# Driving the precomputed down-projection weight sums from the up-projection's store points instead of from a tick counter

A Trainium2 kernel in Tile, reviewed for correctness before it was run.

## The reference

~~~python
import jax, jax.numpy as jnp
from jax import lax
import numpy as np
D_MODEL = 1024
BATCH = 1
SEQ = 1024
DEPTH = 2
CHUNK = 64
POOL_WINDOWS = (2, 4, 8, 16)
POOL_GROUPS = len(POOL_WINDOWS)
D_POOL = D_MODEL // 2
POOL_GW = D_POOL // POOL_GROUPS
D_CONV = D_MODEL // 2
CONV_WIDTH = 31
D_IN_EVEN = D_POOL + 2 * D_CONV
D_MIX_EVEN = D_POOL + D_CONV
SGU_LEN = 2 * CHUNK
SGU_HEADS = 4
D_SGU = D_MODEL
SGU_HD = D_SGU // SGU_HEADS
D_FF = 2816
FFN_CONV_WIDTH = 3
N_EVEN = (DEPTH + 1) // 2
N_ODD = DEPTH // 2
EPS = 1e-6
kernel_name = "pool_conformer_sgu_convffn_hybrid"
def rms_norm(x, g):
    xf = x.astype(jnp.float32)
    y = xf * lax.rsqrt(jnp.mean(xf * xf, axis=-1, keepdims=True) + EPS)
    return (y * g.astype(jnp.float32)).astype(x.dtype)
def layer_norm(x, g, b):
    xf = x.astype(jnp.float32)
    mu = jnp.mean(xf, axis=-1, keepdims=True)
    xc = xf - mu
    var = jnp.mean(xc * xc, axis=-1, keepdims=True)
    y = xc * lax.rsqrt(var + EPS) * g.astype(jnp.float32) + b.astype(jnp.float32)
    return y.astype(x.dtype)
def causal_dwconv(x, w, b):
    k, c = w.shape
    y = lax.conv_general_dilated(
        x, w.astype(x.dtype)[:, None, :], window_strides=(1,), padding=[(k - 1, 0)],
        dimension_numbers=("NWC", "WIO", "NWC"), feature_group_count=c)
    return y + b.astype(x.dtype)
def multiscale_pool_residual(u):
    s = u.shape[1]
    uf = u.astype(jnp.float32)
    cs = jnp.pad(jnp.cumsum(uf, axis=1), ((0, 0), (1, 0), (0, 0), (0, 0)))
    pos = jnp.arange(s)
    outs = []
    for g, w in enumerate(POOL_WINDOWS):
        c = cs[:, :, g]
        lower = jnp.pad(c, ((0, 0), (w - 1, 0), (0, 0)))[:, :s]
        cnt = jnp.minimum(pos + 1, w).astype(jnp.float32)[None, :, None]
        outs.append((c[:, 1:] - lower) / cnt)
    pooled = jnp.stack(outs, axis=2)
    return (pooled - uf).astype(u.dtype)
def pool_conv_mixer(h, w_in, pool_w, pool_scale, conv_w, conv_b, cn_g, cn_b, w_out):
    bsz, s, _ = h.shape
    z = h @ w_in
    za = z[..., :D_POOL]
    zb_val = z[..., D_POOL:D_POOL + D_CONV]
    zb_gate = z[..., D_POOL + D_CONV:]
    pa = multiscale_pool_residual(za.reshape(bsz, s, POOL_GROUPS, POOL_GW))
    ya = jnp.einsum("bsgc,gcd->bsgd", pa, pool_w).reshape(bsz, s, D_POOL) * pool_scale
    gl = zb_val * jax.nn.sigmoid(zb_gate)
    yb = jax.nn.silu(layer_norm(causal_dwconv(gl, conv_w, conv_b), cn_g, cn_b))
    return jnp.concatenate([ya, yb], axis=-1) @ w_out
def sgu_mixer(h, w_in, vn_g, vn_b, w_s, b_s, w_out):
    bsz, s, _ = h.shape
    z = jax.nn.gelu(h @ w_in, approximate=False)
    u, v = jnp.split(z, 2, axis=-1)
    v = layer_norm(v, vn_g, vn_b)
    n = s // SGU_LEN
    v = v.reshape(bsz, n, SGU_LEN, SGU_HEADS, SGU_HD)
    mask = jnp.tril(jnp.ones((SGU_LEN, SGU_LEN), dtype=bool))
    ws = jnp.where(mask[None], w_s, jnp.zeros_like(w_s)).astype(v.dtype)
    sv = jnp.einsum("hqp,bnphd->bnqhd", ws, v) + b_s.T.astype(v.dtype)[None, None, :, :, None]
    return (u * sv.reshape(bsz, s, D_SGU)) @ w_out
def conv_ffn(h, w_up, conv_w, conv_b, w_down):
    z = causal_dwconv(h @ w_up, conv_w, conv_b)
    a, g = jnp.split(z, 2, axis=-1)
    return (jax.nn.silu(g) * a) @ w_down
def setup_inputs(seed: int = 0) -> dict:
    key = jax.random.key(seed)
    ks = iter(jax.random.split(key, 32))
    def nrm(shape, scale):
        return jax.random.normal(next(ks), shape, jnp.float32) * scale
    def gain(shape):
        return 1.0 + nrm(shape, 0.02)
    return {
        "x": nrm((BATCH, SEQ, D_MODEL), 1.0),
        "ev_w_in": nrm((N_EVEN, D_MODEL, D_IN_EVEN), D_MODEL ** -0.5),
        "ev_pool_w": nrm((N_EVEN, POOL_GROUPS, POOL_GW, POOL_GW), POOL_GW ** -0.5),
        "ev_pool_scale": gain((N_EVEN, D_POOL)),
        "ev_conv_w": nrm((N_EVEN, CONV_WIDTH, D_CONV), CONV_WIDTH ** -0.5),
        "ev_conv_b": nrm((N_EVEN, D_CONV), 0.02),
        "ev_cn_g": gain((N_EVEN, D_CONV)),
        "ev_cn_b": nrm((N_EVEN, D_CONV), 0.02),
        "ev_w_out": nrm((N_EVEN, D_MIX_EVEN, D_MODEL), D_MIX_EVEN ** -0.5),
        "od_w_in": nrm((N_ODD, D_MODEL, 2 * D_SGU), D_MODEL ** -0.5),
        "od_vn_g": gain((N_ODD, D_SGU)),
        "od_vn_b": nrm((N_ODD, D_SGU), 0.02),
        "od_w_s": nrm((N_ODD, SGU_HEADS, SGU_LEN, SGU_LEN), SGU_LEN ** -0.5),
        "od_b_s": nrm((N_ODD, SGU_HEADS, SGU_LEN), 0.02),
        "od_w_out": nrm((N_ODD, D_SGU, D_MODEL), D_SGU ** -0.5),
        "ffn_w_up": nrm((DEPTH, D_MODEL, 2 * D_FF), D_MODEL ** -0.5),
        "ffn_conv_w": nrm((DEPTH, FFN_CONV_WIDTH, 2 * D_FF), FFN_CONV_WIDTH ** -0.5),
        "ffn_conv_b": nrm((DEPTH, 2 * D_FF), 0.02),
        "ffn_w_down": nrm((DEPTH, D_FF, D_MODEL), D_FF ** -0.5),
        "mix_norm_g": gain((DEPTH, D_MODEL)),
        "ffn_norm_g": gain((DEPTH, D_MODEL)),
        "final_norm_g": gain((D_MODEL,)),
    }
def reference(x, ev_w_in, ev_pool_w, ev_pool_scale, ev_conv_w, ev_conv_b, ev_cn_g, ev_cn_b,
              ev_w_out, od_w_in, od_vn_g, od_vn_b, od_w_s, od_b_s, od_w_out,
              ffn_w_up, ffn_conv_w, ffn_conv_b, ffn_w_down,
              mix_norm_g, ffn_norm_g, final_norm_g):
    for l in range(DEPTH):
        h = rms_norm(x, mix_norm_g[l])
        i = l // 2
        if l % 2 == 0:
            x = x + pool_conv_mixer(h, ev_w_in[i], ev_pool_w[i], ev_pool_scale[i],
                                    ev_conv_w[i], ev_conv_b[i], ev_cn_g[i], ev_cn_b[i],
                                    ev_w_out[i])
        else:
            x = x + sgu_mixer(h, od_w_in[i], od_vn_g[i], od_vn_b[i], od_w_s[i], od_b_s[i],
                              od_w_out[i])
        x = x + conv_ffn(rms_norm(x, ffn_norm_g[l]), ffn_w_up[l], ffn_conv_w[l],
                         ffn_conv_b[l], ffn_w_down[l])
    return rms_norm(x, final_norm_g)
_first_inputs = setup_inputs
def setup_inputs(seed=0):
    import zlib
    import numpy as np
    out = dict(_first_inputs(seed))
    spreads = {}
    factors = {'ev_pool_scale': 4.755,
     'ev_conv_b': 3.378,
     'ev_cn_g': 5.334,
     'ev_cn_b': 6.501,
     'od_vn_g': 8.0,
     'od_vn_b': 8.0,
     'od_b_s': 5.919,
     'ffn_conv_b': 3.22,
     'mix_norm_g': 3.075,
     'ffn_norm_g': 3.156,
     'final_norm_g': 2.753}
    for name, (base, spread) in spreads.items():
        noise = np.random.default_rng([zlib.crc32(name.encode()), seed]).standard_normal(out[name].shape)
        drawn = base * np.exp(spread * noise) if base else spread * noise
        out[name] = __import__('jax').numpy.asarray(drawn.astype(out[name].dtype))
    for name, factor in factors.items():
        out[name] = (out[name] * factor).astype(out[name].dtype)
    return out
_drawn_inputs = setup_inputs
def setup_inputs(seed=0):
    import zlib
    import numpy as np
    out = dict(_drawn_inputs(seed))
    spreads = {}
    factors = {'ev_cn_g': 16.396,
     'ev_cn_b': 14.254,
     'od_vn_g': 42.027,
     'od_vn_b': 41.798,
     'od_b_s': 31.504,
     'final_norm_g': 20.642,
     'ev_pool_scale': 3.537,
     'ffn_conv_b': 3.458,
     'ffn_norm_g': 3.464}
    for name, (base, spread) in spreads.items():
        noise = np.random.default_rng([zlib.crc32(name.encode()), seed]).standard_normal(out[name].shape)
        drawn = base * np.exp(spread * noise) if base else spread * noise
        out[name] = __import__('jax').numpy.asarray(drawn.astype(out[name].dtype))
    for name, factor in factors.items():
        out[name] = (out[name] * factor).astype(out[name].dtype)
    return out
~~~

## The kernel before

This version passed the check below.

Parts that the change does not touch are left out, as marked.

~~~python
from contextlib import ExitStack, contextmanager, nullcontext
import numpy as np
import concourse.bass as bass
import concourse.tile as tile
from concourse import mybir
from concourse._compat import with_exitstack
from concourse.masks import make_identity
F32 = mybir.dt.float32
F32R = mybir.dt.float32r
BF16 = mybir.dt.bfloat16
AF = mybir.ActivationFunctionType
ALU = mybir.AluOpType
PSUM = bass.MemoryType.PSUM
P = 128
D = 1024
S = 1024
HS = S // 2
KT = D // P
DP = 512
WINDOWS = (2, 4, 8, 16)
CW = 31
DFF = 2816
NF = DFF // P
NB = 2
PAD = 32
NSIDE = (9, 6, 8, 12)
BUFS = {"wr": 2, "wh": 4}
FFN_BUFS = {"hl": 4, "raw": 2, "z": 3}
LEAD = 6
LN0 = (36, 10, 4)
LN1 = (8, 10, 5)
WARM = 9
N0LAG = (20, 33)
NORM_LAG = ((8, 10), (6, 5))
SUM_STEPS = 22
EPS = 1e-6
COLS = {}
_n = 0
for _name, _w in (
    ("mix_g", 2 * KT),
    ("ffn_g", 2 * KT),
    ("fin_g", KT),
    ("pool_scale", 4),
    ("conv_w", 4 * CW),
    ("conv_b", 4),
    ("cn_g", 4),
    ("cn_b", 4),
    ("vn_g", KT),
    ("vn_b", KT),
    ("fconv_w", 2 * 3 * 2 * NF),
    ("fconv_b", 2 * 2 * NF),
):
    COLS[_name] = _n
    _n += _w
NCOLS = _n
@with_exitstack
def trunk_kernel(ctx: ExitStack, tc: tile.TileContext, a: dict, out: bass.AP):
    nc = tc.nc
    xT, cols_d = a["xT"], a["cols"]
    const = ctx.enter_context(tc.tile_pool(name="const", bufs=1))
    xpool = ctx.enter_context(tc.tile_pool(name="xpool", bufs=1))
    actp = ctx.enter_context(tc.tile_pool(name="actp", bufs=28))
    npool = ctx.enter_context(tc.tile_pool(name="npool", bufs=2))
    tiny = ctx.enter_context(tc.tile_pool(name="tiny", bufs=2))
    weights = {t: ctx.enter_context(tc.tile_pool(name=t, bufs=n)) for t, n in BUFS.items()}
    now = {"turn": {}, "spare": None}
    @contextmanager
    def stage(name, psum):
        with (
            tc.tile_pool(name=name, bufs=1, reuse_waits="tile") as mp,
            tc.tile_pool(name=f"ps_{name}", bufs=psum, space=PSUM, reuse_waits="tile") as pp,
        ):
            now.update(mp=mp, pp=pp, spare=None)
            yield mp
    def buf(tag, shape, dtype, name):
        return weights[tag].tile(shape, dtype, tag=tag, name=name)
    def ffn_buf(tag, dtype, name, own=None):
        if own is None and tag != "z":
            own = now["turn"][tag] = not now["turn"].get(tag, False)
        if own is False:
            return buf({"raw": "wr", "hl": "wh"}[tag], [P, 2, HS], dtype, name)
        return now["mp"].tile([P, 2, HS], dtype, tag=tag, name=name, bufs=FFN_BUFS[tag])
    def sooner(n):
        return tc.high_priority(offset=n)
    def ps(name):
        if now["spare"]:
            return bank(now["spare"], name)
        return now["pp"].tile([P, HS], F32, tag="pp", name=name)
    def ps2(name):
        return [ps(f"{name}_{h}") for h in range(2)]
    def width(h):
        return HS if h < 2 else HS // 2
    def half(h):
        lo = h * HS if h < 2 else HS + (h - 2) * HS // 2
        return slice(lo, lo + width(h))
    pend = []
    def later(n, fn):
        pend.append([n, fn])
    def tick(n=1):
        for p in pend:
            p[0] -= n
        while True:
            due = [p for p in pend if p[0] <= 0]
            if not due:
# ... lines 105 to 107 left out
    zero = const.tile([P, HS], BF16, name="zero")
    nc.vector.memset(zero, 0.0)
    ident = const.tile([P, P], F32, name="ident")
    make_identity(nc, ident)
    ones = const.tile([P, 1], F32, name="ones")
    nc.vector.memset(ones, 1.0)
    mean_c = const.tile([P, 1], F32, name="mean_c")
    nc.vector.memset(mean_c, 1.0 / DP)
    mhalf = const.tile([P, 4], F32, name="mhalf")
    nc.vector.memset(mhalf, -0.5)
    inv_cnt = const.tile([P, 16], F32, name="inv_cnt")
    for t in range(16):
        nc.gpsimd.memset(inv_cnt[:, t : t + 1], 1.0 / (t + 1))
    table = const.tile([P, 1], F32, name="table")
    nc.scalar.activation(table, ones, AF.Sigmoid)
    g0 = const.tile([P, KT], F32, name="g0")
    nc.scalar.dma_start(g0, cols_d[:, COLS["mix_g"] : COLS["mix_g"] + KT])
    cols = const.tile([P, NCOLS], F32, name="cols")
    def col(name, i):
        c = COLS[name] + i
        return cols[:, c : c + 1]
    def split(src, H, L, leng=None):
        made = nc.scalar.copy(H, src)
        (leng or nc.gpsimd).tensor_tensor(L, src, H.bitcast(F32), op=ALU.subtract)
        return made
    def load_split(src_ap, shape, name, leng=None):
        raw = buf("wr", shape, F32, f"r_{name}")
        nc.sync.dma_start(raw, src_ap)
        H, L = [buf("wh", shape, F32R, f"{i}_{name}") for i in "HL"]
        split(raw, H, L, leng)
        return H, L
    def wtile(w_d, name, leng=None):
        return load_split(w_d, [P, KT, P], name, leng=leng)
    def mm3(outs, wH, wL, xs, first, last):
# ... lines 142 to 155 left out
    def gemm_pair(Ws, act, name):
        pts = [[None, None] for _ in range(2)]
        for h in range(2):
            for i in range(2):
# ... lines 160 to 172 left out
    def rstd(st, n, scale, name):
        v = tiny.tile([P, n], F32, tag="v", name=f"v_{name}")
        nc.vector.tensor_scalar(v, st[:, :n], scale, EPS, op0=ALU.mult, op1=ALU.add)
        r = tiny.tile([P, n], F32, tag="r", name=f"r_{name}")
# ... lines 177 to 190 left out
    x = [xpool.tile([P, S], F32, name=f"x{k}") for k in range(KT)]
    class Norm:
# ... lines 193 to 195 left out
        def feed(self, k, h, eng=nc.vector):
            n = f"{self.name}{k}{h}"
            acc = self.acc[h]
            sq = self.pool.tile([P, width(h)], F32, tag=self.tags[eng in acc], name=f"sq_{n}", bufs=2)
            nc.scalar.activation(sq, x[k][:, half(h)], AF.Square)
            if eng in acc:
                eng.tensor_tensor(acc[eng], acc[eng], sq, op=ALU.add)
            else:
                acc[eng] = sq
        def apply(self, h, fn, d0, d1):
            n = f"{self.name}{h}"
            def stats():
                st = ps(f"st_{n}")
                token_sums(st, list(self.acc[h].values()))
                with sooner(300):
                    r = rstd(st, width(h) // P, 1.0 / D, n)
                later(d1, lambda: fn(h, bcast(r, n)))
            later(d0, stats)
        def to(self, act, pace):
            def fn(h, rb):
                def one(k):
                    hf = npool.tile([P, HS], F32, tag="hf", name=f"hf_{self.name}{k}{h}", bufs=3)
# ... lines 218 to 220 left out
                    H, L = act_half(act, k, h)
                    split(hf, H, L, nc.vector if k % 2 == 0 else nc.gpsimd)
                for k in range(KT):
                    later(pace[h] * k, lambda k=k: one(k))
            return fn
    def new_act(n):
        return [[None, None] for _ in range(n)]
    def act_half(act, k, h):
        t = actp.tile([P, 2, HS], F32R, tag="act", name=f"act{k}{h}")
        act[k][h] = [t[:, i] for i in range(2)]
        return act[k][h]
    def out_proj(w_d, act, nxt, fin, name, order=range(KT)):
        for h in range(2):
            for m in range(KT):
                W = wtile(w_d[m], f"{name}{m}_{h}")
# ... lines 236 to 241 left out
    def put_set(sets, p, src, leng):
        t = actp.tile([P, 2, HS], F32R, tag="act", name="set")
        nc.scalar.copy(t[:, 0], src)
        leng.tensor_tensor(t[:, 1], src, t[:, 0].bitcast(F32), op=ALU.subtract)
        sets[p].append((t[:, 0], t[:, 1]))
    def new_sets():
        return {p: [] for p in range(1, 8)}
    def hf_tile(name):
        return npool.tile([P, HS], F32, tag="hf", name=name, bufs=3)
# ... lines 251 to 254 left out
    def bank(tag, name):
        return now["pq"].tile([P, HS], F32, tag=tag, name=name)
    class Quad:
        def __init__(self, name, load, sets, evict):
            self.name, self.sets, self.evict = name, sets, evict
            self.load, self.a, self.sums = load, None, None
        def blocks(self, own=None):
            if self.a is None:
                self.a = self.load(own)
            return self.a
        def parts(self, src, name, own=None):
            t = ffn_buf("hl", F32R, f"w{name}_{self.name}", own)
            H, L = [t[:, i].rearrange("p (k c) -> p k c", c=P) for i in range(2)]
# ... lines 268 to 270 left out
        def operand(self, p):
            a11, a12, a21, a22 = self.blocks()
            if p == 5:
                s = ffn_buf("hl", F32, f"S_{self.name}")
                self.sums = [s[:, i].rearrange("p (k c) -> p k c", c=P) for i in range(2)]
                s1, s2 = self.sums
                nc.gpsimd.tensor_tensor(s1, a21, a22, op=ALU.add)
                nc.gpsimd.tensor_tensor(s2, s1, a11, op=ALU.subtract)
            if p == 7:
                s3, s4 = self.sums
                nc.gpsimd.tensor_tensor(s3, a11, a21, op=ALU.subtract)
                nc.gpsimd.tensor_tensor(s4, a12, s4, op=ALU.subtract)
            src = {1: a11, 2: a12, 4: a22}[p] if p in (1, 2, 4) else self.sums[{5: 0, 6: 1, 7: 0, 3: 1}[p]]
            return self.parts(src, p)
        def product(self, W, B, o, start):
# ... lines 286 to 291 left out
                now["primed"][tag] = now["primed"].get(tag, 0) + 1
                nc.tensor.matmul(o, zero[:, :P], zero, start=True, stop=True)
            nc.scalar.copy(o, src)
            return o
        def step(self, p):
            W, B = self.operand(p), self.sets[p]
            if p == 1:
                self.qa = bank("qa", f"qa_{self.name}")
                self.product(W, B, self.qa, True)
                self.qb = self.copy_on("qb", self.qa)
            elif p == 5:
                self.qe = bank("qe", f"qe_{self.name}")
                self.product(W, B, self.qe, True)
                self.s5 = hf_tile(f"s5_{self.name}")
                nc.scalar.copy(self.s5, self.qe)
            elif p == 6:
                self.product(W, B, self.qb, False)
                nc.vector.tensor_tensor(self.qe, self.qb, self.s5, op=ALU.add)
            elif p == 2:
                self.product(W, B, self.qa, False)
                self.evict(0, 0, self.qa)
            elif p == 7:
                self.product(W, B, self.qb, False)
                c22 = ps(f"c22_{self.name}")
                nc.vector.tensor_tensor(c22, self.qb, self.s5, op=ALU.add)
                self.evict(1, 1, c22)
            elif p == 3:
                self.product(W, B, self.qe, False)
                self.evict(0, 1, self.qe)
            else:
                self.product(W, B, self.qb, False)
                self.evict(1, 0, self.qb)
        def ready(self, own):
            with sooner(1000 if own else 0):
                a = self.blocks(own)
                self.W = {i: self.parts(a[i], f"e{i}", own) for i in (0, 2, 1, 3)}
        def early(self):
            W, o = self.W, [None, None]
            self.on = [None, None]
            for part in range(2):
                o[part] = bank("qa", f"qa_{self.name}")
                self.product(W[2 * part], self.sets[1], o[part], True)
                with sooner(200):
                    self.on[part] = self.copy_on(("qb", "qe")[part], o[part])
            for part in range(2):
                self.product(W[2 * part + 1], self.sets[2], o[part], False)
                with sooner(200):
                    self.evict(part, 0, o[part])
        def late(self):
            for part in range(2):
                for i, p in enumerate((5, 3)):
                    self.product(self.W[2 * part + i], self.sets[p], self.on[part], False)
                with sooner(200):
                    self.evict(part, 1, self.on[part])
    def run_quads(quads, n_early, then):
        for i, q in enumerate(quads[:n_early]):
            q.ready(i == 0)
        for q in quads[:n_early]:
            q.early()
        for q in quads[:n_early]:
            q.late()
        later(SUM_STEPS, then)
        n = len(quads)
        order = [(n_early, 1), (n_early, 5)]
        for i in range(n_early, n):
            order += [(i, 6), (i, 2), (i + 1, 1), (i, 7), (i, 3), (i + 1, 5), (i, 4)]
        for i, p in order:
            if i < n:
                quads[i].step(p)
    def first_sets(nxt, sets):
        b0, b1 = [], []
        n = nxt.name
        def minus(eng, o, one, two):
            eng.tensor_tensor(o, one, two, op=ALU.subtract)
        def others(k):
            last = k == 3
            b12, b22 = b1[k][:, 0], b1[k][:, 1]
            t1, b21 = b0[k][:, 0], b0[k][:, 1]
            minus(nc.vector, t1, b22, t1)
            put_set(sets, 6, t1, nc.vector)
            t4 = hf_tile(f"t4_{n}") if last else b21
            minus(nc.gpsimd, t4, b21, t1)
            put_set(sets, 4, t4, nc.gpsimd)
            t3 = hf_tile(f"t3_{n}") if last else b12
            minus(nc.gpsimd, t3, b22, b12)
            put_set(sets, 7, t3, nc.vector)
        def fn(h, rb):
            def norm(k, o):
                nc.vector.scalar_tensor_tensor(
                    o, x[k][:, half(h)], col(nxt.g, nxt.off + k), rb, op0=ALU.mult, op1=ALU.mult
                )
            for k in range(4):
                b = actp.tile([P, 2, HS], F32, tag="act", name=f"b{h}_{n}{k}")
                (b1 if h else b0).append(b)
                for i in range(2):
                    norm(k + 4 * i, b[:, i])
                if h == 0:
                    for i in range(2):
                        put_set(sets, 1 + i, b[:, i], (nc.vector, nc.gpsimd)[i])
                else:
                    put_set(sets, 3, b[:, 1], nc.gpsimd)
                    t1 = b0[k][:, 0]
                    minus(nc.vector, t1, b[:, 0], t1)
                    put_set(sets, 5, t1, nc.vector)
                    later(14 + 6 * k, lambda k=k: others(k))
        return fn
    NP = NF // 2
    EARLY = 2
    def up(layer, sets, hid_d, sums_d):
        stores = []
        def load(j):
            def fn(own=None):
                raws = []
                for part in range(2):
                    r = ffn_buf("raw", F32, f"r_u{layer}_{part}_{j}", own)
                    r = r.rearrange("p i (k c) -> p (i k) c", c=P)
                    nc.sync.dma_start(r, a["w_up"][layer, part * NF + j])
                    raws.append(r)
                return raws[0][:, :4], raws[0][:, 4:], raws[1][:, :4], raws[1][:, 4:]
            return fn
        def evict(j):
            z, edge, done, kept = [None, None], [None, None], [], []
            def new_z(part):
                if part == 1 and j == EARLY - 1:
                    return [
                        npool.tile([P, HS], F32, tag="sq", name=f"z{part}{h}_{layer}_{j}", bufs=2) for h in range(2)
                    ]
                t = ffn_buf("z", F32, f"z{part}_{layer}_{j}")
                return [t[:, h] for h in range(2)] + [t]
            def fn(part, h, src):
                f = part * NF + j
                w = [col("fconv_w", (layer * 3 + i) * 2 * NF + f) for i in range(3)]
                b = col("fconv_b", layer * 2 * NF + f)
                if z[part] is None:
                    z[part] = new_z(part)
                o = z[part][h]
                nc.scalar.activation(o, src, AF.Identity, bias=b, scale=w[2])
                for s in (1, 2):
                    nc.vector.scalar_tensor_tensor(
                        o[:, s:], src[:, : HS - s], w[2 - s], o[:, s:], op0=ALU.mult, op1=ALU.add
                    )
                done.append((part, h))
                if h == 0:
                    edge[part] = src[:, HS - 2 :]
                    if (part, 1) not in done:
                        if not kept:
                            kept.append(tiny.tile([P, 2, 2], F32, tag="edge", name=f"edge{layer}_{j}", bufs=3))
                        e = kept[0][:, part]
                        nc.scalar.copy(e, edge[part])
                        edge[part] = e
                if (part, 0) in done and (part, 1) in done:
                    o, e = z[part][1], edge[part]
                    for i, c, t in ((0, 1, 1), (0, 0, 0), (1, 1, 0)):
                        oc = o[:, i : i + 1]
                        nc.scalar.activation(oc, e[:, c : c + 1], AF.Identity, bias=oc, scale=w[t])
                if len(done) == 4:
                    for h in range(2):
                        sg = ps(f"sg{layer}_{j}{h}")
                        on_act = nc.scalar.activation(sg, z[1][h], AF.Sigmoid)
                        nc.vector.tensor_tensor(sg, z[1][h], sg, op=ALU.mult)
                        on_dve = nc.vector.tensor_tensor(z[0][h], z[0][h], sg, op=ALU.mult)
                    now["gate"] = on_act.ins, on_dve.ins
                    def store():
                        nc.sync.dma_start(hid_d[j // 2][:, j % 2], z[0][2])
                    if j < NF - 2:
                        store()
                    else:
                        stores.append(store)
            return fn
        run_quads(
            [Quad(f"u{layer}_{j}", load(j), sets, evict(j)) for j in range(NF)],
            EARLY,
            lambda: weight_sums(layer, sums_d),
        )
        return stores
    CHUNKS = 2 * NP
    def weight_sums(layer, sums_d):
        w = a["w_down"][layer]
        def loads(n):
            i, cs = n // 2, slice(n % 2 * 2 * P, (n % 2 + 1) * 2 * P)
            ts = []
            for c, tag in enumerate(("acc", "sq")):
                t = npool.tile([P, 2, 2 * P], F32, tag=tag, name=f"ws{c}_{layer}_{n}", bufs=2)
                nc.sync.dma_start(t, w[:, c, i, :, cs].rearrange("r p c -> p r c"))
                ts.append(t)
            def sums():
                (a11, a21), (a12, a22) = [[t[:, r] for r in range(2)] for t in ts]
                tt(nc.vector, a22, a21, a22, ALU.add)
                tt(nc.vector, a21, a11, a21)
                tt(nc.vector, a11, a22, a11)
                tt(nc.vector, a12, a12, a11)
                for t, d in zip(ts, sums_d):
                    nc.sync.dma_start(d[i // 2][:, :, i % 2, cs], t)
            return sums
        def go(n, sums=None):
            if sums:
                sums()
            if n < CHUNKS:
                made = loads(n)
                later(SUM_STEPS, lambda: go(n + 1, made))
        go(0)
    def tt(eng, o, one, two, op=ALU.subtract):
        eng.tensor_tensor(o, one, two, op=op)
    def down(layer, hid_d, sums_d, nxt, fin, stores):
        A, B = [[None] * 4 for _ in range(2)]
        one, two_, raws = {}, {}, {}
        n_raw = [0]
        def hidden(i, h):
            d = one if h else two_
            if i not in d:
                t = actp.tile([P, 2, HS], F32, tag="act", name=f"hid{h}_{layer}_{i}")
                nc.sync.dma_start(t, hid_d[i][:, :, h])
                d[i] = [t[:, 0], t[:, 1]]
            return d[i]
        def operand_w(p, i):
            if i % 2 == 0:
                n = min(2, NP - i)
                own = n_raw[0] % 3 == 0 if n_raw[0] >= 6 else None
                t = ffn_buf("z" if own else "raw", F32, f"d{p}_{layer}_{i}")
                n_raw[0] += 1
                if p in (1, 2, 4):
                    r, c = {1: (0, 0), 2: (0, 1), 4: (1, 1)}[p]
                    src = a["w_down"][layer, r, c, i : i + n].rearrange("i p c -> p i c")
                else:
                    k, r = {6: (0, 0), 7: (0, 1), 3: (1, 0), 5: (1, 1)}[p]
                    src = sums_d[k][i // 2][:, r, :n]
                made = nc.sync.dma_start(t[:, :n], src)
                if stores and i == 2:
                    with tc.issue_after(made.ins):
                        while stores:
                            stores.pop(0)()
                raws[p] = t
            src = raws[p][:, i % 2]
            t = ffn_buf("hl", F32R, f"w{p}_{layer}_{i}")
            nc.scalar.copy(t[:, 0], src)
            tt(nc.gpsimd, t[:, 1], src, t[:, 0].bitcast(F32))
            return t[:, 0], t[:, 1]
        def operand(p, i):
            b11, b21 = hidden(i, 1)
            b12, b22 = hidden(i, 0) if p not in (1, 2) else (None, None)
            if p == 5:
                tt(nc.vector, b11, b12, b11)
            elif p == 6:
                tt(nc.vector, b11, b22, b11)
            elif p == 7:
                tt(nc.vector, b12, b22, b12)
            elif p == 4:
                tt(nc.vector, b21, b21, b11)
            src = {1: b11, 5: b11, 6: b11, 3: b22, 7: b12, 2: b21, 4: b21}[p]
            s = {p: []}
            put_set(s, p, src, nc.vector)
            return s[p][0]
        def product(q, O, W, X, first, last):
            c = slice(q * P, (q + 1) * P)
            matmul3(O[q], W[0][:, c], W[1][:, c], *X, first, last)
            tick()
        def step(p, i):
            O, first = {2: (B, True), 1: (A, True), 5: (B, True), 6: (A, False), 3: (B, False), 7: (A, False)}[p]
            first = first and i == 0
            with ExitStack() as order:
                if p == 1 or (p == 2 and i >= 3):
                    for ins in now["gate"]:
                        order.enter_context(tc.issue_after(ins))
                W, X = operand_w(p, i), operand(p, i)
            for q in range(4):
                if first:
                    tag = (("qb", "qb", "pp", "pp"), ("qe", "qe", "qa", "qa"))[O is B][q]
                    O[q] = ps(f"p{p}_{layer}_{q}") if tag == "pp" else bank(tag, f"p{p}_{layer}_{q}")
                product(q, O, W, X, first, i == NP - 1)
        def take(O, q, part, h, final=False):
            m = 2 * q + part
            xs = x[m][:, half(h)]
            with sooner(100):
                nc.vector.tensor_tensor(xs, O[q], xs, op=ALU.add)
                if final:
# ... lines 567 to 570 left out
        def two(p, r, lag, after_p, after_r):
# ... lines 572 to 578 left out
            after_r()
        two(2, 1, 3, lambda: takes(B, 0, 1), lambda: takes(A, 0, 1))
        two(5, 6, 2, lambda: takes(B, 1, 0), lambda: takes(A, 0, 0))
        two(3, 7, 2, lambda: takes(B, 0, 0, True), lambda: takes(A, 1, 0, True))
        now["spare"] = "qe"
        nxt.apply(0, fin, 5, 8)
        tail = NP - 3
        ops = []
        for i in range(NP):
            ops.append((operand_w(4, i), operand(4, i)))
            if i == 3:
                for q in range(4):
# ... lines 591 to 599 left out
    def ffn(layer, sets, nxt, fin):
        hid_d = [tc.dram_tile([P, 2, 2, HS], F32, name=f"hid{layer}_{i}") for i in range(NP)]
        sums_d = [
            [tc.dram_tile([P, 2, 2, HS], F32, name=f"sums{layer}_{k}_{i}") for i in range((NP + 1) // 2)]
            for k in range(2)
        ]
        with (
            tc.tile_pool(name=f"pq{layer}", bufs=2, space=PSUM, reuse_waits="tile") as pq,
            stage(f"ffn{layer}", 2),
        ):
            now.update(pq=pq, primed={})
            stores = up(layer, sets, hid_d, sums_d)
            down(layer, hid_d, sums_d, nxt, fin, stores)
            while pend and layer == NB - 1:
                tick()
    with stage("mix0", 8) as mp:
        pw = mp.tile([P, 4, P], F32, name="pw")
        gl = [mp.tile([P, PAD + S], F32, name=f"gl{c}") for c in range(4)]
        for c in range(4):
            nc.gpsimd.memset(gl[c][:, :PAD], 0.0)
        y = [[None, None] for _ in range(4)]
        def conv(c, h, acc):
            def src(k):
# ... lines 623 to 627 left out
            nc.scalar.activation(acc, src(CW - 1), AF.Identity, bias=col("conv_b", c), scale=w(CW - 1))
            side = None
            for k in range(NSIDE[c]):
                pr = mp.tile([P, HS], F32, tag="pr" if k else "side", name=f"pr{n}_{k}", bufs=2)
                nc.scalar.activation(pr, src(k), AF.Copy, scale=w(k))
                if side is None:
                    side = pr
                else:
                    nc.gpsimd.tensor_tensor(side, side, pr, op=ALU.add)
            for k in range(CW - 2, NSIDE[c] - 1, -1):
                yield nc.vector.scalar_tensor_tensor(acc, src(k), w(k), acc, op0=ALU.mult, op1=ALU.add)
            if h == 0:
                y[c][0] = mp.tile([P, HS], F32, tag="y", name=f"y{c}0", bufs=4)
            else:
                y[c][1] = gl[c][:, PAD + HS :]
            nc.vector.tensor_tensor(y[c][h], acc, side, op=ALU.add)
        def convs(a_, b_, lead=0):
            runs = [conv(*i, ps("pc%d%d" % i)) for i in (a_, b_)]
            for step in range(lead):
                ins = next(runs[0])
            with tc.issue_after(ins.ins) if lead else nullcontext():
                while runs:
                    runs = [r for r in runs if next(r, None) is not None]
        n0 = [Norm("mix_g", 0, "n0"), Norm("mix_g", 0, "n0", mp, ("side", "pr"))]
        h0 = new_act(KT)
        rb = [mp.tile([P, HS], F32, tag="y", name=f"rb{h}", bufs=4) for h in range(2)]
# ... lines 654 to 657 left out
        for h in range(2):
            src = a["ev_in"][4 + 4 * h]
            raw = buf("wr", [P, KT, P], F32, f"r_first{h}")
            W = [buf("wh", [P, KT, P], F32R, f"{i}_first{h}") for i in "HL"]
            first.append(W)
            step = 4 if h else 2
            for lo in range(0, KT, step):
                ks = slice(lo, lo + step)
                nc.sync.dma_start(raw[:, ks], src[:, ks])
                last_split = split(raw[:, ks], W[0][:, ks], W[1][:, ks], nc.vector)
                if not h:
                    for k in range(lo, lo + step):
                        nc.sync.dma_start(x[k][:, half(0)], xT[k * P : (k + 1) * P, half(0)])
            if h:
                for k in range(KT):
                    nc.sync.dma_start(x[k][:, half(1)], xT[k * P : (k + 1) * P, half(1)])
        nc.scalar.dma_start(cols, cols_d)
        nc.sync.dma_start(pw, a["pool_w"].rearrange("g c d -> c g d"))
        for h in range(2):
            for k in range(KT):
                xk, g = x[k][:, half(h)], g0[:, k : k + 1]
                H, L = act_half(h0, k, h)
                made = nc.scalar.activation(H, xk, AF.Copy, scale=g)
                nc.vector.scalar_tensor_tensor(L, xk, g, H.bitcast(F32), op0=ALU.mult, op1=ALU.subtract)
        p0 = []
# ... lines 683 to 686 left out
        for h in range(2):
            with tc.issue_after((made if h else last_split).ins):
                for k in range(KT):
                    n0[h].feed(k, h, nc.gpsimd if k % 2 and not h else nc.vector)
            n0[h].apply(h, have_rb, N0LAG[h], 3)
        def w_in(f):
            return wtile(a["ev_in"][f], f"win{f}")
        def glu(c, pv, pg):
            for h in range(2):
                g = gl[c][:, PAD + h * HS : PAD + (h + 1) * HS]
                nc.vector.tensor_tensor(g, pg[h], rb[h], op=ALU.mult)
                nc.scalar.activation(g, g, AF.Sigmoid)
                (nc.gpsimd if c else nc.vector).tensor_tensor(g, g, rb[h], op=ALU.mult)
                nc.vector.tensor_tensor(g, pv[h], g, op=ALU.mult)
        def val_gate(c):
            pv, pg = [gemm(w_in(f), h0, f"vg{f}") for f in (4 + c, 8 + c)]
            glu(c, pv, pg)
        ya = [None] * 4
        def pool_group(g, delay):
            w = WINDOWS[g]
            n = HS + 16
            pz = gemm(w_in(g), h0, f"za{g}")
            pa = actp.tile([P, S], F32, tag="act", name=f"pa{g}")
            for h in range(2):
                u = npool.tile([P, n], F32, tag="hf", name=f"u{g}{h}", bufs=3)
                if h == 0:
                    nc.gpsimd.memset(u[:, :16], 0.0)
                else:
                    nc.vector.tensor_tensor(u[:, :16], pz[0][:, HS - 16 :], rb[0][:, HS - 16 :], op=ALU.mult)
                nc.vector.tensor_tensor(u[:, 16:], pz[h], rb[h], op=ALU.mult)
                s, width = u, 1
                while width < w:
                    t = npool.tile([P, n], F32, tag="acc", name=f"s{g}{h}_{width}")
# ... lines 720 to 728 left out
            def mix():
# ... lines 730 to 732 left out
                H, L = [actp.tile([P, S], F32R, tag="act", name=f"ya{i}{g}") for i in "HL"]
                sc = col("pool_scale", g)
                ya[g] = [(H[:, half(h)], L[:, half(h)]) for h in range(2)]
                for p, (H, L) in zip(pt, ya[g]):
                    nc.scalar.activation(H, p, AF.Copy, scale=sc)
                    nc.vector.scalar_tensor_tensor(L, p, sc, H.bitcast(F32), op0=ALU.mult, op1=ALU.subtract)
            later(delay, mix)
        yb = new_act(4)
        def ln(h, d):
            acc = None
            def center():
                nonlocal acc
# ... lines 745 to 747 left out
                for c in range(4):
                    nc.vector.tensor_tensor(y[c][h], y[c][h], mb, op=ALU.subtract)
                    if c == 0:
                        acc = npool.tile([P, HS], F32, tag="acc", name=f"lacc{h}")
                        nc.scalar.activation(acc, y[c][h], AF.Square)
                    else:
                        sq = npool.tile([P, HS], F32, tag="sq", name=f"lsq{c}{h}", bufs=2)
                        nc.scalar.activation(sq, y[c][h], AF.Square)
                        nc.vector.tensor_tensor(acc, acc, sq, op=ALU.add)
                later(d[1], var)
            def var():
                st = ps(f"st_ln{h}")
                token_sums(st, [acc])
                r = rstd(st, 4, 1.0 / DP, f"ln{h}")
                later(d[2], lambda: swish(r))
            def swish(r):
                rb = bcast(r, f"ln{h}")
                for c in range(4):
# ... lines 766 to 768 left out
                    sg = npool.tile([P, HS], F32, tag="hf", name=f"ysg{c}{h}", bufs=3)
                    nc.scalar.activation(sg, yt, AF.Sigmoid, bias=b)
                    nc.vector.scalar_tensor_tensor(yt, yt, b, sg, op0=ALU.add, op1=ALU.mult)
                    H, L = act_half(yb, c, h)
                    split(yt, H, L, nc.vector if c % 2 == 0 else nc.gpsimd)
            later(d[0], center)
        n1 = Norm("ffn_g", 0, "n1")
        h1 = new_sets()
# ... lines 777 to 780 left out
        def out_ya():
            for m in range(KT):
                if m % 2 == 0:
                    W = wout(m, slice(0, 4), f"evoa{m}")
# ... lines 785 to 789 left out
        def out_yb(h):
            for m in range(KT):
                if m % 2 == 0:
                    W = wout(m, slice(4, 8), f"evob{m}{h}")
# ... lines 794 to 820 left out
    with stage("mix1", 8) as mp:
        bias = mp.tile([P, KT, P], F32, name="bias")
        ws = mp.tile([P, 4, P], F32, name="ws")
        def spatial_weights():
            bs = buf("wr", [P, 4, P], F32, "bs")
            nc.sync.dma_start(ws, a["wsT"])
            nc.sync.dma_start(bs, a["b_s"].partition_broadcast(P))
            nc.gpsimd.affine_select(
                out=ws, in_=ws, pattern=[[0, 4], [1, P]], compare_op=ALU.is_ge, fill=0.0, base=0,
# ... lines 830 to 841 left out
        def evict_u(j, pt):
            ut = actp.tile([P, S], F32, tag="act", name=f"ut{j}")
            for h in range(2):
                nc.scalar.activation(ut[:, half(h)], pt[h], AF.Gelu)
            u.append(ut)
        Ws = [wtile(a["od_u"][j], f"odu{j}") for j in range(2)]
        for j, pt in enumerate(gemm_pair(Ws, h2, "odu")):
            evict_u(j, pt)
        later(8, spatial_weights)
        for j in range(2, KT):
            evict_u(j, gemm(wtile(a["od_u"][j], f"odu{j}"), h2, f"odu{j}"))
        v = [[None, None] for _ in range(2)]
        def gate_in(h):
            for ch in range(2):
                pts = [ps(f"pv{h}{ch}_{i}") for i in range(4)]
                for k2 in range(4):
                    src = a["od_in"][k2 * 2 * P : (k2 + 1) * 2 * P, D + ch * HS : D + (ch + 1) * HS]
                    H, L = load_split(src.rearrange("(k p) c -> p k c", p=P), [P, 2, HS], f"wv{h}{ch}{k2}")
# ... lines 860 to 869 left out
                vt = mp.tile([P, 4, HS], F32, tag="v", name=f"v{h}{ch}", bufs=3)
# ... lines 871 to 873 left out
            st = tiny.tile([P, 4, 2, 6], F32, tag="bst", name=f"bst{h}", bufs=1)
            mv = tiny.tile([P, 4, 2], F32, tag="bmv", name=f"bmv{h}", bufs=1)
# ... lines 876 to 879 left out
            ve = tiny.tile([P, 4], F32, tag="v", name=f"ve{h}")
            nc.vector.tensor_scalar(ve, mv[:, :, 1], 1.0, EPS, op0=ALU.mult, op1=ALU.add)
            vr = tiny.tile([P, 4], F32, tag="r", name=f"vr{h}")
# ... lines 883 to 890 left out
        def spatial(h, j):
# ... lines 892 to 901 left out
            H, L = act_half(uv, j, h)
            split(ut, H, L, nc.vector if j % 2 == 0 else nc.gpsimd)
        gate_in(0)
        for j in range(KT):
            later(28 + 4 * j, lambda j=j: spatial(0, j))
        gate_in(1)
        tick(1000)
        for j in range(KT):
            later(28 + 4 * j, lambda j=j: spatial(1, j))
        n3 = Norm("ffn_g", KT, "n3")
        h3 = new_sets()
        out_proj(a["od_out"], uv, n3, first_sets(n3, h3), "odo")
    n4 = Norm("fin_g", 0, "n4")
    def final(h, rb):
        def store(k):
            xk = x[k][:, half(h)]
            nc.vector.scalar_tensor_tensor(xk, xk, col("fin_g", k), rb, op0=ALU.mult, op1=ALU.mult)
            nc.sync.dma_start(out[k * P : (k + 1) * P, half(h)], xk)
        for k in range(KT):
            later(0, lambda k=k: store(k))
    ffn(1, h3, n4, final)
def _tiles(w):
# ... lines 924 to 931 left out
def kernel(**inputs):
# ... lines 933 to 966 left out
    aps = {
        k: nc.dram_tensor(f"in_{k}", v.shape, mybir.dt.from_np(v.dtype), kind="ExternalInput").ap()
        for k, v in arrays.items()
    }
    out = nc.dram_tensor("outT", (D, S), F32, kind="ExternalOutput").ap()
    with tile.TileContext(nc, schedule_with_timeline_sim=True) as tc:
        with tc.manual_schedule(engines={mybir.EngineType.PE}):
            trunk_kernel(tc, aps, out)
    r = run_bass_kernel_spmd(nc, [{f"in_{k}": v for k, v in arrays.items()}], core_ids=[0])
    return np.ascontiguousarray(r.results[0]["outT"].T)[None]
~~~

## The change

The sums of `w_down` blocks that the down projection needs are built during the up projection, in 22 chunks of load, four VectorE operations and store. The change drops the `SUM_STEPS` tick pacing. Each chunk is now attached to a finished hidden block: its VectorE work is queued behind the block's last gate multiply, and its DMAs behind the block's hidden store. Three blocks, listed in `SUM_TWICE`, load two chunks so that all chunks fit into the available blocks.

~~~diff
--- before.py
+++ after.py
@@ -31,9 +31,9 @@
 LN1 = (8, 10, 5)
 WARM = 9
 N0LAG = (20, 33)
 NORM_LAG = ((8, 10), (6, 5))
-SUM_STEPS = 22
+SUM_TWICE = (5, 10, 15)
 EPS = 1e-6
 COLS = {}
 _n = 0
 for _name, _w in (
@@ -342,16 +342,15 @@
                 for i, p in enumerate((5, 3)):
                     self.product(self.W[2 * part + i], self.sets[p], self.on[part], False)
                 with sooner(200):
                     self.evict(part, 1, self.on[part])
-    def run_quads(quads, n_early, then):
+    def run_quads(quads, n_early):
         for i, q in enumerate(quads[:n_early]):
             q.ready(i == 0)
         for q in quads[:n_early]:
             q.early()
         for q in quads[:n_early]:
             q.late()
-        later(SUM_STEPS, then)
         n = len(quads)
         order = [(n_early, 1), (n_early, 5)]
         for i in range(n_early, n):
             order += [(i, 6), (i, 2), (i + 1, 1), (i, 7), (i, 3), (i + 1, 5), (i, 4)]
@@ -398,8 +397,9 @@
     NP = NF // 2
     EARLY = 2
     def up(layer, sets, hid_d, sums_d):
         stores = []
+        more_sums = weight_sums(layer, sums_d)
         def load(j):
             def fn(own=None):
                 raws = []
                 for part in range(2):
@@ -451,19 +451,17 @@
                         nc.vector.tensor_tensor(sg, z[1][h], sg, op=ALU.mult)
                         on_dve = nc.vector.tensor_tensor(z[0][h], z[0][h], sg, op=ALU.mult)
                     now["gate"] = on_act.ins, on_dve.ins
                     def store():
-                        nc.sync.dma_start(hid_d[j // 2][:, j % 2], z[0][2])
+                        return nc.sync.dma_start(hid_d[j // 2][:, j % 2], z[0][2])
                     if j < NF - 2:
-                        store()
+                        made = store()
+                        if j >= EARLY - 1:
+                            more_sums(j, on_dve.ins, made.ins)
                     else:
                         stores.append(store)
             return fn
-        run_quads(
-            [Quad(f"u{layer}_{j}", load(j), sets, evict(j)) for j in range(NF)],
-            EARLY,
-            lambda: weight_sums(layer, sums_d),
-        )
+        run_quads([Quad(f"u{layer}_{j}", load(j), sets, evict(j)) for j in range(NF)], EARLY)
         return stores
     CHUNKS = 2 * NP
     def weight_sums(layer, sums_d):
         w = a["w_down"][layer]
@@ -482,15 +480,18 @@
                 tt(nc.vector, a12, a12, a11)
                 for t, d in zip(ts, sums_d):
                     nc.sync.dma_start(d[i // 2][:, :, i % 2, cs], t)
             return sums
-        def go(n, sums=None):
-            if sums:
-                sums()
-            if n < CHUNKS:
-                made = loads(n)
-                later(SUM_STEPS, lambda: go(n + 1, made))
-        go(0)
+        made, n = [], [0]
+        def go(j, on_dve, on_sp):
+            with tc.issue_after(on_dve), tc.issue_after(on_sp):
+                while made:
+                    made.pop(0)()
+                for _ in range(2 if j in SUM_TWICE else 1):
+                    if n[0] < CHUNKS:
+                        made.append(loads(n[0]))
+                        n[0] += 1
+        return go
     def tt(eng, o, one, two, op=ALU.subtract):
         eng.tensor_tensor(o, one, two, op=op)
     def down(layer, hid_d, sums_d, nxt, fin, stores):
         A, B = [[None] * 4 for _ in range(2)]
~~~

## The check

The check is the build for the chip, then a run in the instruction-level simulator with its race detector on. The run must end, and the outputs must be finite and agree with the reference within bounds. The ways it can end:

A. it passes
B. a data race: two accesses to the same memory (SBUF, PSUM or DRAM) that nothing orders, a PSUM bank conflict among them
C. a semaphore race: a wait that different increments can meet, or an increment or clear that is not ordered with a wait and can change what the wait sees
D. deadlock or hang: instructions wait on each other for ever, whether the build finds the cycle, the simulator stops, or the run times out
E. NaN or inf turns up in an output or on the way
F. wrong values: finite, but they differ from the reference by more than the check allows
G. a read of memory that was never written or still holds another tile's data, or an access out of bounds
H. the build refuses the kernel: no space, an operand or instruction that the hardware rules do not allow, or a check of the builder such as low-precision accumulation
I. the chip stops the program with an error

## The review, before the run

**Count of chunks against calls.** This place deserves the least trust. `NF` is 2816 / 128 = 22, `NP` is 11 and `CHUNKS = 2 * NP` is 22. `more_sums` runs only where `j < NF - 2` and `j >= EARLY - 1`, so for j = 1 to 19, which is 19 calls. With `SUM_TWICE = (5, 10, 15)` these make 19 + 3 = 22 loads.

Each call first drains `made`, which holds the previous call's chunks, and then loads new ones. By trip:
- j=1 loads 0. j=4 sums 2 and loads 3.
- j=5 sums 3 and loads 4 and 5. j=10 loads 10 and 11.
- j=15 loads 16 and 17. j=18 sums 19 and loads 20.
- j=19 sums 20 and loads 21.

The `sums` closure of chunk 21 needs a twentieth call. For j = 20 and 21 the code takes `stores.append(store)`. `down` later pops only those stores, and `store` never calls `more_sums`. `run_quads` no longer takes a `then`. The old `go` ran once more with n = 22 just to run the last `sums()`; the new one has no such flush.

**What that leaves unwritten.** Chunk 21 has i = 10 and `cs` = 256:512. Its store would be `d[i // 2][:, :, i % 2, cs]`, that is `sums_d[k][5][:, :, 0, 256:512]` for both k. Nothing else writes there.

**Whether it is read.** In `operand_w` for p = 5, 6, 3 and 7 at i = 10, n = min(2, 1) = 1 and `src = sums_d[k][i // 2][:, r, :n]` takes all 512 columns of that row. Columns 256:512 are the stationary operand for q = 2 and 3 in `product`. So the DMA reads DRAM bytes that no instruction wrote, already in layer 0. The simulator has NaN there.

Chunk 20 wrote columns 0:256 of the same DRAM tiles, so a build check for a wholly unwritten tile would probably not catch this.

**Order of evictions.** Early blocks finish in `late()` as 0 then 1. Later ones finish at p = 4 in index order. `len(done) == 4` is met once per j. The count above is therefore exact.

**Slots.** Tags `acc` and `sq` have two buffers. A double load fills both, and the next call traces the sums and stores before new loads. At j = 1 both `sq` slots hold `z[1]`, whose last reader precedes `on_dve`, so chunk 0 can follow. Chunk 21's tiles are written and never read; they can be released after the DMA, so the next norm gets its slots. No cycle is visible.

**`issue_after` edges.** `on_dve` and `made.ins` are traced before the block, so all edges point backwards. The edges are NoSync, but Tile still derives the data dependencies of the loads, sums and stores through the tiles.

**DRAM ordering.** The sums stores and the `operand_w` reads go through Tile's DRAM tiles, so the written regions are tracked. No data race was found.

**Names and pacing.** `weight_sums` and `tt` are closures defined before `up` is called. The `.ins` handles match their uses elsewhere. Removing the `later` chain leaves other pending entries in order.

**Numerics.** The arithmetic in `sums` is unchanged, so finished chunks hold the same values.

The remaining doubt is the form of the report: a refused read of unwritten memory, or the NaN one instruction later.

Chances: A 3, B 1, C 1, D 3, E 38, F 3, G 49, H 2, I 0.

Forecast: G

## The result

The version produced NaN or inf.

~~~text
NonfiniteError: sums0_1_5_2303 has 32768 nan elements, 50%
~~~

## The repair

A later version passed the same check. Against the failing version:

~~~diff
--- before.py
+++ after.py
@@ -26,19 +26,19 @@
 NSIDE = (9, 6, 8, 12)
 BUFS = {"wr": 2, "wh": 4}
 FFN_BUFS = {"hl": 4, "raw": 2, "z": 3}
 LEAD = 6
 LN0 = (36, 10, 4)
 LN1 = (8, 10, 5)
 WARM = 9
 N0LAG = (20, 33)
 NORM_LAG = ((8, 10), (6, 5))
-SUM_TWICE = (5, 10, 15)
+SUM_TWICE = (4, 8, 12, 16)
 EPS = 1e-6
 COLS = {}
 _n = 0
 for _name, _w in (
     ("mix_g", 2 * KT),
     ("ffn_g", 2 * KT),
     ("fin_g", KT),
     ("pool_scale", 4),
     ("conv_w", 4 * CW),
~~~

## Why

**The fault.** The new pacing loads all 22 chunks but runs `sums()` for only 21 of them. Chunk n is loaded in one call of `go`, and its sums and store run in the next call, through `while made: made.pop(0)()`. The calls come from `if j < NF - 2:` together with `if j >= EARLY - 1:`. With `NF` = 22 and `EARLY` = 2 that is j = 1 to 19, or 19 calls.

`SUM_TWICE = (5, 10, 15)` adds three loads, so 19 + 3 = 22 = `CHUNKS`. Counted out:
- j = 1 to 4 load chunks 0 to 3, and j = 5 loads 4 and 5.
- j = 6 to 9 load 6 to 9, and j = 10 loads 10 and 11.
- j = 11 to 14 load 12 to 15, and j = 15 loads 16 and 17.
- j = 16 to 19 load 18, 19, 20 and 21.

The last load falls on the last call. Chunk 21 stays in `made`, because blocks 20 and 21 take `stores.append(store)` and never call `more_sums`. The old `go` called itself once more with n = 22, which ran the last `sums()` and loaded nothing. That call has no counterpart in the new code.

**From there to the message.** Chunk 21 has i = 10 and `cs` = 256:512. Its store, `nc.sync.dma_start(d[i // 2][:, :, i % 2, cs], t)`, would fill columns 256:512 of row 0 in `sums_d[k][5]` for both k. No other printed line writes them.

`operand_w` reads that row at i = 10 with n = 1: `src = sums_d[k][i // 2][:, r, :n]`. This covers 128 × 512 = 65536 elements, of which 128 × 256 = 32768 were never written.

The tool reports 32768 NaN elements, 50%, in `sums0_1_5_2303`. The printed name pattern `sums{layer}_{k}_{i}` makes that layer 0, k = 1, tile 5. Chunk 20's store covers 65536 elements too, but all of its data comes from loaded weights, so it does not explain a half of NaN. The read does.

**The repair.** `SUM_TWICE = (4, 8, 12, 16)` adds a fourth double load. By j = 18 the loads number 18 + 4 = 22: j = 16 loads 18 and 19, j = 17 loads 20, j = 18 loads 21. At j = 19 the guard `if n[0] < CHUNKS` stops any load, and the drain runs chunk 21's sums and stores.

This cures the fault, since the missing columns are now written. The repair changes no other line. What the count needs is at least four entries among the calls up to j = 18; moving 5, 10 and 15 is not needed by the count. `(5, 10, 15)` with one more such entry, or a final drain after `run_quads` with no further load, would also close it by count (not run).

**Not settled.** k = 1 is read by p = 5 and p = 3, and both would show the same numbers. `two(5, 6, ...)` stands before `two(3, 7, ...)` in the code, but the body of `two` is left out. The suffix 2303 is also unexplained.

## On a chip

It would do harm on a chip as well: by the code, nothing writes those columns there either, and `product` uses columns 256:512 as the stationary operand for q = 2 and 3 in p = 5, 6, 3 and 7. In those four products the accumulators `O[2]` and `O[3]`, half of the four, would then take in whatever the DRAM held, most likely as wrong values without an error. What DRAM holds before a first write is not shown.

## The review in hindsight

The review named the cause exactly and chose another letter. The deciding step was its trip count: "j=19 sums 20 and loads 21", followed by "The `sums` closure of chunk 21 needs a twentieth call." It also derived the right DRAM range and the right readers. The tool's 32768 elements, 50%, match the part of that range which one read, with one `r`, covers.

The letter went wrong in the last steps. The review wrote "The simulator has NaN there" and noted that chunk 20 had written columns 0:256 of the same tiles. It still gave G 49 against E 38, leaning towards a refused read of unwritten bytes.

The code already leaned the other way. `sums_d` tiles come from `tc.dram_tile`, each under its own name, and no earlier tile is shown to own those bytes. A hole in a partly written float32 DRAM tile of its own carries only the NaN fill, so a finiteness check is the natural first report. The review's closing doubt allowed for "the NaN one instruction later"; the tool named the sums tile itself.

## What to carry to other kernels

When a loop that loads in one trip and finishes in the next is moved onto a fixed set of calls, count the finishing steps as well as the loads: N chunks must all be loaded by the call before the last, or a final drain must follow. A total that comes out exactly at N loads is the case to suspect. Then take the last chunk's output slice and find its writer. An unwritten part of a partly written DRAM tile showed up here as NaN with a count that equals the missing part of one read, so the tile's name and that count together help to identify the chunk.
